# A change to a kernel

A Trainium2 kernel in raw Bass for eight cores. Each change is traced through the code before it is run; then its result is given, and at the end why.

## The inputs

From the reference program:

~~~python
D_MODEL = 1024
BATCH = 1
SEQ = 512
DEPTH = 2
DEC_BATCH = 8
DEC_SEQ = 4
PAST_LEN = 4096
PAGE_SIZE = 128
N_EVEN = (DEPTH + 1) // 2
N_ODD = DEPTH // 2
D_A = D_MODEL // 2
CONV_W = 31
D_B = D_MODEL // 2
POOL_WINDOWS = (2, 4, 8, 16)
N_POOL_GROUPS = len(POOL_WINDOWS)
POOL_G = D_B // N_POOL_GROUPS
MAX_WIN = max(POOL_WINDOWS)
D_C = D_MODEL
H_C = 8
DH_C = D_C // H_C
CHUNK = 128
D_FF = 4 * D_MODEL
N_MOD = 6
EPS = 1e-6
kernel_name = "hybrid_conv_pool_gmlp_decoder_step"
_drawn_inputs = setup_inputs
def setup_inputs(seed: int = 0) -> dict:
    key = jax.random.key(seed)
    ks = iter(jax.random.split(key, 40))
    f32 = jnp.float32
    nrm = lambda shape, s: jax.random.normal(next(ks), shape, f32) * s
    gain = lambda shape: 1.0 + nrm(shape, 0.1)
    return {
        "x_prompt": nrm((BATCH, SEQ, D_MODEL), 1.0),
        "x_sample": nrm((DEC_BATCH, DEC_SEQ, D_MODEL), 1.0),
        "c_prompt": nrm((BATCH, D_MODEL), 1.0),
        "c_sample": nrm((DEC_BATCH, D_MODEL), 1.0),
        "state_conv": nrm((N_EVEN, DEC_BATCH, CONV_W - 1, D_A), 0.5),
        "state_pool": nrm((N_EVEN, DEC_BATCH, MAX_WIN - 1, D_B), 1.0),
        "w_ada": nrm((DEPTH, D_MODEL, N_MOD * D_MODEL), 0.5 * D_MODEL ** -0.5),
        "b_ada": nrm((DEPTH, N_MOD * D_MODEL), 0.1),
        "g_mix": gain((DEPTH, D_MODEL)),
        "g_ffn": gain((DEPTH, D_MODEL)),
        "w_in_ab": nrm((N_EVEN, D_MODEL, 2 * D_A + D_B), D_MODEL ** -0.5),
        "w_dw": nrm((N_EVEN, CONV_W, D_A), CONV_W ** -0.5),
        "b_dw": nrm((N_EVEN, D_A), 0.02),
        "g_conv_ln": gain((N_EVEN, D_A)),
        "b_conv_ln": nrm((N_EVEN, D_A), 0.02),
        "w_pool": nrm((N_EVEN, N_POOL_GROUPS, POOL_G, POOL_G), POOL_G ** -0.5),
        "s_pool": gain((N_EVEN, D_B)),
        "w_out_ab": nrm((N_EVEN, D_A + D_B, D_MODEL), (D_A + D_B) ** -0.5),
        "w_in_c": nrm((N_ODD, D_MODEL, 2 * D_C), D_MODEL ** -0.5),
        "g_v_ln": gain((N_ODD, D_C)),
        "b_v_ln": nrm((N_ODD, D_C), 0.02),
        "w_spatial": nrm((N_ODD, H_C, CHUNK, CHUNK), CHUNK ** -0.5),
        "b_spatial": gain((N_ODD, H_C, CHUNK)),
        "w_out_c": nrm((N_ODD, D_C, D_MODEL), D_C ** -0.5),
        "w_ffn1": nrm((DEPTH, D_MODEL, D_FF), D_MODEL ** -0.5),
        "w_ffn2": nrm((DEPTH, D_FF, D_MODEL), D_FF ** -0.5),
        "g_final": gain((D_MODEL,)),
    }
def setup_inputs(seed=0):
    import zlib
    import numpy as np
    out = dict(_drawn_inputs(seed))
    spreads = {}
    factors = {'b_dw': 8.0, 'g_conv_ln': 3.177, 'b_conv_ln': 23.103, 'b_v_ln': 2.96, 's_pool': 2.822}
    for name, (base, spread) in spreads.items():
        noise = np.random.default_rng([zlib.crc32(name.encode()), seed]).standard_normal(out[name].shape)
        drawn = base * np.exp(spread * noise) if base else spread * noise
        out[name] = __import__('jax').numpy.asarray(drawn.astype(out[name].dtype))
    for name, factor in factors.items():
        out[name] = (out[name] * factor).astype(out[name].dtype)
    return out
~~~

## The kernel

This version passes the check below. Parts that the changes do not touch are left out, as marked.

~~~python
from contextlib import ExitStack
import numpy as np
import concourse.bass as bass
from concourse import mybir
ALU = mybir.AluOpType
ACT = mybir.ActivationFunctionType
F32 = mybir.dt.float32
F32R = mybir.dt.float32r
CORES = 8
P = 128
D = 1024
KT = D // P
SEQ, BATCH_S, SEQ_S = 512, 8, 4
PROMPT_CORES = SEQ // P
ROLES = (0, 4, 1, 5, 2, 6, 3, 7)
CORE_OF = [ROLES.index(role) for role in range(CORES)]
SEQS = BATCH_S // (CORES - PROMPT_CORES)
DA = D // 2
AT = DA // P
TAPS = 31
HIST = TAPS - 1
# ... lines 22 to 27 stand in the diff
EPS = 1e-6
NMOD = 6
SH1, SC1, GT1, SH2, SC2, GT2 = range(NMOD)
KINDS = {SH1: 0, SC1: 1, SH2: 2, SC2: 3}
HALO = 32
SPLIT = 32
CONDS = 32
# ... lines 35 to 37 left out
GROUPS = 4
GW = D // GROUPS
BANK = 512
BLOCK = 2 * D
PITCH = BLOCK + 64
ROWS = 2 * P
RING = 11
AHEAD = 3
HALVES = 4
DVE_TILES = AT - 2
# ... lines 48 to 52 left out
V_BADA = 4 * KT
V_BDW = V_BADA + 2 * len(KINDS) * KT
V_WDW = V_BDW + AT
V_GCLN = V_WDW + TAPS * AT
V_BCLN, V_SPOOL = V_GCLN + AT, V_GCLN + 2 * AT
# ... lines 58 to 61 left out
C_SEL = 0
# ... lines 63 to 67 left out
C_ALL = C_HIST + 2 * P
N_X, N_HALO, N_CONV, N_FFN0, N_ODD, N_V, N_FFN1, N_FINAL = range(8)
class Own:
    def __init__(self, eng, sem):
        self.eng, self.sem, self.n = eng, sem, 0
    def step(self, instruction):
        instruction.then_inc(self.sem, 1)
        self.n += 1
    def after(self):
        self.eng.wait_ge(self.sem, self.n)
def transposed_behind(order):
    return {order.index(("ffn2", layer, q, 0)) - 2: q for layer in (order[0][1],) for q in range(QUARTERS)}
def ffn_order(layer):
    steps = [("ffn1", 0), ("ffn1", 1), ("ffn2", 0), ("ffn1", 2), ("ffn2", 1), ("ffn1", 3), ("ffn2", 2), ("ffn2", 3)]
    return [(name, layer, q, c) for name, q in steps for c in range(4)]
def stream_order():
    def ada(layer, *kinds):
        return [("ada", layer, i, c) for i in kinds for c in range(4)]
# ... lines 86 to 99 stand in the diff
    uses = [(("ada", 0, SC1), "F1"), (("xt", N_X, 0), "T0"), (("xt", N_X, 1), "T1"), (("ada", 0, SH1), "Y"),
            ("halo_t", "F0"),
            ("in_ab", "F0"), ("in_ab_halo", "Y"), ("in_pool", "F1"),
            ("a_t", "T1"), ("a_halo_t", "F0"), ("conv_pe", "F0"), ("pool_d", "F1"),
            ("pool_mix", "Y"), (("ada", 0, SH2), "T1"), ("conv_t", "T0"), (("ada", 0, SC2), "F1"),
            ("conv_n", "F0"), (("ada", 0, GT1), "T1"), ("out_ab", "Y"), (("gate", 0, GT1), "F1"),
            (("ada", 0, GT2), "F0"), (("ada", 1, SH1), "F1"),
            (("xt", N_FFN0, 0), "T0"), (("xt", N_FFN0, 1), "T1"), (("gate", 0, GT2), "Y")]
    def ffn(layer):
        f, t = (lambda q: (("f", layer, q), f"F{q % 2}")), (lambda q: [(("ft", layer, q, b), f"T{b}") for b in range(2)])
        return [f(0), f(1), *t(0), (("ffn", layer), "Y"), f(2), *t(1), f(3), *t(2), *t(3)]
    uses += ffn(0)
    uses += [("g_v", "F1"), (("ada", 1, SC1), "F0"), ("b_v", "F1"), (("xt", N_ODD, 0), "T0"), (("xt", N_ODD, 1), "T1"),
             ("g_final", "Y"), (("ada", 1, GT1), "F1"),
# ... lines 114 to 121 stand in the diff
        count[region] = count.get(region, 0) + 1
    return of
USE_OF = psum_uses()
def last_block(name):
    if name == "out_ab":
        return BLOCK_OF[(name, OUT_AB_ORDER[-1])]
    if name in ("in_ab", "in_v", "in_u", "out_c"):
        return BLOCK_OF[(name, 3)]
    if name == "in_ab_halo":
# ... lines 131 to 136 stand in the diff
        return BLOCK_OF[("ffn1", *name[1:], 3)]
    if name[0] == "ffn":
        return BLOCK_OF[("ffn2", name[1], QUARTERS - 1, 3)]
    return None
def full_counts():
    count, of = {}, {}
    for name, (region, _) in USE_OF.items():
        if last_block(name) is None:
# ... lines 145 to 157 left out
FIRST, SECOND_BANK = slice(0, BANK), slice(BANK, D)
GATED = ("out_ab", ("ffn", 0), "out_c", ("ffn", 1))
XN_OF = {n: i for i, n in enumerate((N_X, N_HALO, N_CONV, N_FFN0, N_ODD, N_FFN1))}
def decoder_step(nc, I, O):
    ctx = ExitStack()
    with ctx:
        def sb(name, shape, dt=F32, where=ctx):
            return where.enter_context(nc.sbuf_tensor(name, shape, dt))
        def sem(name):
            return ctx.enter_context(nc.semaphore(name))
        raw = sb("raw", [P, RING, BLOCK])
# ... lines 169 to 171 left out
        xn = sb("xn", [P, D])
# ... lines 173 to 175 left out
        gates = sb("gates", [P, 2, D])
        gate_rows = sb("gate_rows", [P, 2, GW])
# ... lines 178 to 182 left out
        slot = sb("slot", [P, C_ALL])
        cT = sb("cT", [P, KT, CONDS])
# ... lines 185 to 200 left out
        with ExitStack() as zone:
            r = sb("r", [P, 2, D], where=zone)
            ft_hi = sb("ft_hi", [P, KT, P], F32R, where=zone)
            ft_lo = sb("ft_lo", [P, KT, P], F32R, where=zone)
            u = sb("u", [P, D], where=zone)
            v = sb("v", [P, D], where=zone)
        rows = broad[0:1, :, :]
        conv_n = acc.rearrange("p j c -> p (j c)")
        pool_diag = gates.rearrange("p g (n c) -> p (g n) c", c=P)
        affine, affine_sig = sig.rearrange("p (j t) -> p j t", j=AT), d
        c_rows = early[:, E_C:E_C + 2 * KT].rearrange("p (k v) -> p k v", v=2)
        vec, ident = early[:, E_VEC:E_VEC + V_ALL], early[:, E_IDENT:E_IDENT + P]
        hist_halo = slot[:, C_HIST:C_HIST + 2 * P].rearrange("p (v n) -> p v n", v=2)
        g_v, b_v, g_final = [broad[:, i, :] for i in range(3)]
        psum = ctx.enter_context(nc.psum_tensor("psum", [P, 8, BANK], F32))
        region = {"F0": psum[:, 0:2, :], "F1": psum[:, 2:4, :], "T0": psum[:, 4:5, :], "T1": psum[:, 5:6, :],
                  "Y": psum[:, 6:8, :]}
        raw_full = [sem(f"raw_full{i}") for i in range(RING)]
        psum_full = {n: sem(f"psum_full_{n}") for n in region}
        psum_free = {n: sem(f"psum_free_{n}") for n in region}
        block_used, hi_ready = sem("block_used"), sem("hi_ready")
        lo_ready = sem("lo_ready")
        early_loaded, x_loaded, halo_loaded = sem("early_loaded"), sem("x_loaded"), sem("halo_loaded")
        slot_loaded = sem("slot_loaded")
        rows_loaded, hist_loaded, bias_loaded = sem("rows_loaded"), sem("hist_loaded"), sem("bias_loaded")
        pool_w_loaded, ws_loaded = sem("pool_w_loaded"), sem("ws_loaded")
        const_ready, zeroed, ws_masked = sem("const_ready"), sem("zeroed"), sem("ws_masked")
        dve_step, act_step = sem("dve_step"), sem("act_step")
# ... lines 229 to 234 stand in the diff
        piece_made, piece_hi, piece_lo = sem("piece_made"), sem("piece_hi"), sem("piece_lo")
        sig_ready, tok_ready, a_ready, conv_step = sem("sig_ready"), sem("tok_ready"), sem("a_ready"), sem("conv_step")
        diag_ready, diag_used = sem("diag_ready"), sem("diag_used")
        pool_diag_ready, pool_diag_used = sem("pool_diag_ready"), sem("pool_diag_used")
        d_ready, affine_ready = sem("d_ready"), sem("affine_ready")
        relu_ready, square_ready = sem("relu_ready"), sem("square_ready")
        u_ready, v_ready, y_ready = sem("u_ready"), sem("v_ready"), sem("y_ready")
        out_ready = [sem(f"out_ready{b}") for b in range(2)]
        y_stored, state_stored, v_stored = sem("y_stored"), sem("state_stored"), sem("v_stored")
        def at(name):
            return region[USE_OF[name][0]]
        def full(eng, name):
            n = last_block(name)
            if n is None:
                eng.wait_ge(psum_full[USE_OF[name][0]], FULL_OF[name])
            else:
                eng.wait_ge(block_used, n + 1)
        def raw_landed(eng, n):
            eng.wait_ge(raw_full[n % RING], 16 * (n // RING + 1))
        def parts_ready(eng, s, half):
            eng.wait_ge(lo_ready, 2 * s + half + 1)
        def freed(name):
            return psum_free[USE_OF[name][0]]
        def wide(ap):
            return ap.rearrange("p b n -> p (b n)")
        block = ctx.enter_context(nc.Block())
        @block.sync
        def _(sp):
            def slot_free(n):
                before = n - RING
                if before < 0:
                    return
                if ORDER[before] in SPLIT_OF and ORDER[before][0] not in ("in_ab", "in_pool"):
                    parts_ready(sp, SPLIT_OF[ORDER[before]], 1)
                else:
                    sp.wait_ge(block_used, before + 1)
            def stream(lo, hi):
                for n in range(lo, hi):
                    slot_free(n)
                    sp.dma_start(raw[:, n % RING, :], I["stream"][n, :, 0:BLOCK]).then_inc(raw_full[n % RING], 16)
            sp.dma_start(early[:, :], I["early"]).then_inc(early_loaded, 16)
            stream(0, 1)
            sp.dma_start(x[:, :], I["x"]).then_inc(x_loaded, 16)
            stream(1, 2)
            sp.dma_start(x_halo[:, :], I["x_halo"]).then_inc(halo_loaded, 16)
            stream(2, RING)
            sp.dma_start(slot[:, :], I["slot"]).then_inc(slot_loaded, 16)
            sp.wait_ge(zeroed, 2)
            sp.dma_start(hist[0:LOADED, :], I["hist"]).then_inc(hist_loaded, 16)
            stream(RING, RING + 3)
            for g in range(GROUPS):
                sp.dma_start(gate_bias[32 * g:32 * g + 2, :, :], I["gate_bias"][g]).then_inc(bias_loaded, 16)
            sp.dma_start(w_pool[:, :, :], I["w_pool"]).then_inc(pool_w_loaded, 16)
# ... lines 288 to 298 stand in the diff
        @block.gpsimd
        def _(pool):
            g = nc.gpsimd
            g.memset(cT[:, :, :], 0.0).then_inc(const_ready, 1)
            g.memset(eps[:, :], EPS).then_inc(const_ready, 1)
            g.memset(ones[:, :], 1.0).then_inc(const_ready, 1)
            g.memset(hist[:, :], 0.0).then_inc(zeroed, 1)
# ... lines 306 to 314 left out
            g.dma_start(O["state"][0:LOADED, :], hist[0:LOADED, :]).then_inc(state_stored, 16)
            g.dma_start(O["state"][LOADED:LOADED + TAIL, :], hist[P - TAIL:P, :]).then_inc(state_stored, 16)
            g.dma_start(O["state_halo"], hist_halo[:, :, :]).then_inc(state_stored, 16)
# ... lines 318 to 321 left out
            g.dma_start(O["v"], v[0:LOADED, :]).then_inc(v_stored, 16)
        @block.tensor
        def _(pe):
            def take(name):
                r_name, n = USE_OF[name]
                if n:
                    pe.wait_ge(psum_free[r_name], n)
                return region[r_name]
            def give(name, mm):
                mm.then_inc(psum_full[USE_OF[name][0]], 1)
            def piece_ready(name):
                pe.wait_ge(piece_lo, PIECE_OF[name] + 1)
            def transposes(name, src, rows_in):
                out = take(name)
                for i, ap in enumerate(src):
                    mm = nc.tensor.transpose(out[0:ap.shape[1], 0, i * rows_in:(i + 1) * rows_in], ap,
# ... lines 338 to 343 left out
            def broadcast(name, i):
                out = take(name)
                for b in range(2):
                    mm = nc.tensor.matmul(out[:, b, :], ones[:, :], rows[:, i, b * BANK:(b + 1) * BANK], start=True, stop=True)
                give(name, mm)
            def ada(layer, i, lo=0, hi=4):
                out = take(("ada", layer, i)) if lo == 0 else at(("ada", layer, i))
                for c in range(lo, hi):
                    n = BLOCK_OF[("ada", layer, i, c)]
                    raw_landed(pe, n)
                    for kk in range(2):
                        k = 2 * c + kk
# ... lines 356 to 362 stand in the diff
                out = take(("gate", layer, i))
                pe.wait_ge(gate_rows_ready, n + 1)
                for grp in (0, 2, 1, 3):
                    if grp == 1:
                        pe.wait_ge(gate_half, n + 1)
                    part = slice(32 * grp, 32 * grp + 32)
                    mm = nc.tensor.matmul(out[:, grp // 2, grp % 2 * GW:(grp % 2 + 1) * GW], slot[part, C_SEL:C_SEL + P],
                                          gate_rows[part, n % 2, :], start=True, stop=True, skip_group_check=True)
# ... lines 371 to 376 stand in the diff
                for half in range(2):
                    parts_ready(pe, s, half)
                    n = (2 * s + half) % HALVES
                    w = (w_hi[:, n, :], w_lo[:, n, :])
                    for piece in range(2):
                        b, kk = (half, piece) if by_bank else (piece, half) if banks == 2 else (0, 2 * half + piece)
                        for i, (a, c) in enumerate(((0, 0), (0, 1), (1, 0))):
                            mm = nc.tensor.matmul(out[:, b, :], act[a][:, k0 + kk, :], w[c][:, piece * BANK:(piece + 1) * BANK],
                                                  start=(first and kk == 0 and i == 0),
                                                  stop=(last and kk == 4 // banks - 1 and i == 2), skip_group_check=True)
                    if half == 0:
                        mm.then_inc(half_used, 1)
                    elif signal:
                        mm.then_inc(block_used, 1)
            def halo_product(name, out, k0, parts, first, last):
# ... lines 392 to 394 left out
                for kk in range(kts):
                    for grp in range(GROUPS):
                        mm = nc.tensor.matmul(out[32 * grp:32 * grp + 32, 0:parts * P], h_halo[:, k0 + kk, :], w[:, kk, grp],
                                              start=(first and kk == 0), stop=(last and kk == kts - 1), skip_group_check=True)
                mm.then_inc(block_used, 1)
# ... lines 400 to 405 left out
            def ffn(layer, norm):
# ... lines 407 to 457 left out
            def convolve(lo, hi):
                for tap in range(lo, hi):
                    first = HALO - HIST + tap
                    for bank, tile, matrix, n, ready, used in (
# ... lines 462 to 464 left out
                        mm = nc.tensor.matmul(conv[:, bank, 0:P], matrix[:, tap % n, :], a_ext[:, tile, first:first + P],
                                              start=(tap == 0), stop=(tap == TAPS - 1), skip_group_check=True)
                        if tap < TAPS - 1:
                            mm.then_inc(used, 1)
# ... lines 469 to 474 left out
            for i in range(AT):
                cols = slice(DA + i * P, DA + (i + 1) * P)
                nc.tensor.matmul(out[:, 0, i * P:(i + 1) * P], hist[:, cols], slot[:, C_BAND + i * P:C_BAND + (i + 1) * P],
                                 start=True, stop=False, skip_group_check=True)
                mm = nc.tensor.matmul(out[:, 0, i * P:i * P + REACH], hist_halo[:, 1, :],
                                      slot[:, C_BAND_HALO + i * REACH:C_BAND_HALO + (i + 1) * REACH], start=False, stop=True,
                                      skip_group_check=True)
# ... lines 482 to 486 left out
            for i in range(AT):
                mm = nc.tensor.matmul(out[:, 0, i * P:(i + 1) * P], w_pool[:, i, :], d[:, i, :], start=True, stop=True,
                                      skip_group_check=True)
# ... lines 490 to 498 left out
            for bank in range(2):
                for j in range(AT):
                    mm = nc.tensor.transpose(out_n[:, bank, j * P:(j + 1) * P], conv_n[:, j * P:(j + 1) * P], ident)
# ... lines 502 to 535 left out
            for i in range(HEADS):
                mm = nc.tensor.matmul(out[:, i // 4, i % 4 * P:(i % 4 + 1) * P], ws_t[:, i, :], v[:, i * P:(i + 1) * P],
                                      start=True, stop=True, skip_group_check=True)
            give("spatial", mm)
            gate(1, GT1, 2)
            ada(1, SH2, 0, 3)
            pe.wait_ge(y_ready, 1)
            for b in range(2):
                transposes(("yt", b), [u[:, k * P:(k + 1) * P] for k in range(4 * b, 4 * b + 4)], P)
            ada(1, SH2, 3, 4)
            piece_ready(("yt", 1))
            projection("out_c", (h_hi, h_lo))
# ... lines 548 to 556 stand in the diff
            sc = nc.scalar
            def half_hi(name, half):
                n, s = BLOCK_OF[name], SPLIT_OF[name]
                if s >= 2 and half == 0:
                    act.wait_ge(half_used, s - 1)
                elif s >= 2:
                    act.wait_ge(block_used, SPLITS[s - 2] + 1)
                raw_landed(act, n)
                sc.activation(w_hi[:, (2 * s + half) % HALVES, :], raw[:, n % RING, half * D:(half + 1) * D], ACT.Copy)\
# ... lines 566 to 575 left out
            def std(norm):
                rows_in = HALO if norm == N_HALO else P
                act.wait_ge(var_ready, STD_OF[norm] + 1)
                sc.activation(stat[0:rows_in, norm, 15:16], stat[0:rows_in, norm, 14:15], ACT.Sqrt,
                              bias=eps[0:rows_in, :]).then_inc(std_ready, 1)
# ... lines 581 to 586 left out
            def made_hi(dst, src, name):
                if name in MADE_OF:
                    act.wait_ge(piece_made, MADE_OF[name] + 1)
                sc.activation(dst, src, ACT.Copy).then_inc(piece_hi, 1)
            def norm_pieces_hi(layer, norm, sh, sc_):
# ... lines 592 to 595 left out
                for k in range(4, KT):
                    for c, (lo, hi) in enumerate(((0, SPLIT), (SPLIT, P))):
                        own.step(sc.activation(h[:, k, lo:hi], at(name)[:, 0, k % 4 * P + lo:k % 4 * P + hi], ACT.Identity,
                                               bias=shift[:, k, c:c + 1], scale=scale[:, k, c:c + 1]))
# ... lines 600 to 608 left out
            def copy_out(dst, name, signal=None):
                full(act, name)
                sc.activation(dst, wide(at(name)), ACT.Copy).then_inc(freed(name), 1)
            def ffn_hi(layer, lo, hi):
                for name in ffn_order(layer)[lo:hi]:
                    weights_hi(name)
            def diagonals(lo, hi):
                for tap in range(lo, hi):
# ... lines 617 to 619 left out
                    sc.activation(diag[:, tap % ACT_DIAGS, :], ident, ACT.Copy, scale=vec[:, w:w + 1]).then_inc(diag_ready, 1)
            def ffn(layer):
                order = ffn_order(layer)
                behind = transposed_behind(order)
                for n in range(len(order)):
# ... lines 625 to 628 left out
                    if name == "ffn1" and c == 3:
                        f = ("f", layer, q)
                        full(act, f)
                        if layer or q >= 2:
                            before = (layer, q - 2) if q >= 2 else (layer - 1, q + 2)
                            act.wait_ge(psum_full["T1"], FULL_OF[("ft", *before, 1)])
                        elif q == 0:
                            act.wait_ge(state_stored, 16 * 3)
                        sc.activation(r[:, q % 2, :], wide(at(f)), ACT.Relu).then_inc(relu_ready, 1)
                        act.wait_ge(relu_ready, layer * QUARTERS + q + 1)
                        act.sem_inc(freed(f), 1)
                        sc.activation(r[:, q % 2, :], r[:, q % 2, :], ACT.Square).then_inc(square_ready, 1)
# ... lines 641 to 643 left out
            sc.activation(c_sig[:, :, :], c_rows[:, :, :], ACT.Sigmoid).then_inc(c_sigmoid, 1)
# ... lines 645 to 655 left out
            sc.activation(sig[:, :], at("in_ab")[:, 1, :], ACT.Sigmoid).then_inc(sig_ready, 1)
            sc.activation(sig_halo[:, :], at("in_ab_halo")[:, 0, P:2 * P], ACT.Sigmoid).then_inc(sig_ready, 1)
# ... lines 658 to 663 left out
            sc.activation(a_ext[:, :, 0:HALO], at("a_halo_t")[:, 0, 0:AT * HALO].rearrange("p (j t) -> p j t", j=AT),
                          ACT.Copy).then_inc(a_ready, 1)
# ... lines 666 to 670 left out
            sc.activation(d[:, :, :], at("pool_d")[:, 0, :].rearrange("p (j t) -> p j t", j=AT), ACT.Copy).then_inc(d_ready, 1)
# ... lines 672 to 688 left out
            for j in range(AT):
                sc.activation(affine_sig[:, j, :], at("conv_n")[:, 0, j * P:(j + 1) * P], ACT.Sigmoid,
                              bias=vec[:, V_BCLN + j:V_BCLN + j + 1], scale=vec[:, V_GCLN + j:V_GCLN + j + 1])\
# ... lines 692 to 708 left out
            copy_out(g_final, "g_final")
            four_hi("in_v")
            four_hi("in_u")
            std(N_V)
            full(act, "in_u")
            sc.activation(u[:, :], wide(at("in_u")), ACT.Copy).then_inc(u_ready, 1)
            act.wait_ge(u_ready, 1)
            act.sem_inc(freed("in_u"), 1)
            copy_out(gates[:, 0, :], ("gate", 1, GT1))
            psum_pieces_hi(h_hi, [("yt", 0), ("yt", 1)])
# ... lines 719 to 728 stand in the diff
                cols = slice(b * BANK, (b + 1) * BANK)
                own.step(sc.activation(xn[:, cols], x[:, cols], ACT.Square, scale=D ** -0.5, accum_out=squares[b]))
                own.after()
                if b == 0:
                    own.step(sc.activation(with_eps, squares[0], ACT.Identity, bias=eps[:, :]))
            own.after()
            sc.activation(stat[:, N_FINAL, 15:16], squares[1], ACT.Sqrt, bias=with_eps).then_inc(added_ready, 1)
# ... lines 736 to 741 stand in the diff
            dv = nc.vector
            def half_lo(name, half):
                n, s = BLOCK_OF[name], SPLIT_OF[name]
                dve.wait_ge(hi_ready, 2 * s + half + 1)
                buf = (2 * s + half) % HALVES
                dv.tensor_tensor(w_lo[:, buf, :], raw[:, n % RING, half * D:(half + 1) * D],
                                 w_hi[:, buf, :].bitcast(F32), ALU.subtract).then_inc(lo_ready, 1)
            def weights_lo(name):
                for half in range(2):
                    half_lo(name, half)
# ... lines 752 to 762 left out
            def mean_square(norm, rows_in=P):
                joined(norm, 2, rows_in)
                mean, var, out = [stat[0:rows_in, norm, i:i + 1] for i in (12, 13, 14)]
                dv.scalar_tensor_tensor(out, mean, mean, var, ALU.mult, ALU.add).then_inc(var_ready, 1)
            def variance(norm, halves):
                moments(norm, halves)
                joined(norm, len(halves))
                dv.tensor_copy(stat[:, norm, 14:15], stat[:, norm, 13:14]).then_inc(var_ready, 1)
# ... lines 771 to 778 left out
            def normalise(norm, dst, src, rows_in=P):
                dv.tensor_scalar(dst, src, inverse_root(norm, rows_in), None, ALU.mult).then_inc(xn_ready, 1)
            def modulation(layer, i):
                name, kind = ("ada", layer, i), KINDS[i]
                full(dve, name)
                own.after()
                dv.transpose(mod_t.rearrange("p k c -> p (k c)"), at(name)[:, 0, 0:GW]).then_inc(freed(name), 1)
                dve.wait_ge(freed(name), USE_OF[name][1] + 1)
                dst = mod[:, layer, kind]
                bias = vec[:, V_BADA + (layer * len(KINDS) + kind) * KT:][:, 0:KT].unsqueeze(2).broadcast_to([P, KT, 2])
# ... lines 789 to 794 left out
            def gate(layer, i, n):
                name = ("ada", layer, i)
                full(dve, name)
                dv.tensor_tensor(gate_rows[:, n % 2, :], at(name)[:, 0, 0:GW], gate_bias[:, n, :], ALU.add)\
                  .then_inc(gate_rows_ready, 1)
                dve.wait_ge(gate_rows_ready, n + 1)
                dve.sem_inc(freed(name), 1)
# ... lines 802 to 818 left out
            def piece(dst_lo, src, dst_hi, name):
                dve.wait_ge(piece_hi, PIECE_OF[name] + 1)
                return dv.tensor_tensor(dst_lo, src, dst_hi.bitcast(F32), ALU.subtract).then_inc(piece_lo, 1)
            def norm_pieces_lo(norm):
                for b in range(2):
                    k = slice(4 * b, 4 * b + 4)
                    piece(h_lo[:, k, :], h[:, k, :], h_hi[:, k, :], (norm, b))
            def psum_pieces_lo(lo, hi, names):
                for b, name in enumerate(names):
                    k = slice(4 * b, 4 * b + 4)
                    piece(lo[:, k, :].rearrange("p k t -> p (k t)"), at(name)[:, 0, :],
                          hi[:, k, :].rearrange("p k t -> p (k t)"), name)
                    dve.wait_ge(piece_lo, PIECE_OF[name] + 1)
                    dve.sem_inc(freed(name), 1)
# ... lines 833 to 839 stand in the diff
                    out = wide(at(name))
                    own.step(dv.tensor_tensor(xn[:, cols], out[:, cols], gates[:, n % 2, cols], ALU.mult))
                product(FIRST)
                own.after()
                add(FIRST)
                full(dve, name)
                product(SECOND_BANK)
# ... lines 847 to 852 stand in the diff
            def ffn(layer):
                order = ffn_order(layer)
                behind = transposed_behind(order)
                for n in range(len(order)):
                    if n in behind:
                        q = behind[n]
                        lo, hi = (h_lo, h_hi) if q == QUARTERS - 1 else (ft_lo, ft_hi)
                        psum_pieces_lo(lo, hi, [("ft", layer, q, b) for b in range(2)])
                    if n + AHEAD < len(order):
                        weights_lo(order[n + AHEAD])
# ... lines 863 to 866 left out
            dv.tensor_tensor(cT[:, :, 0:2], c_rows[:, :, :], c_sig[:, :, :], ALU.mult).then_inc(c_silu, 1)
# ... lines 868 to 891 left out
            dv.tensor_tensor(h_halo[:, :, :], at("halo_t")[:, 0, 0:KT * HALO].rearrange("p (k t) -> p k t", k=KT), scale,
                             ALU.mult).then_inc(freed("halo_t"), 1)
            modulation(0, SH1)
            own.after()
            for b in range(2):
                ks = slice(4 * b, 4 * b + 4)
                for c, lo, hi in sides:
                    late = mod[:, 0, KINDS[SH1], ks, c:c + 1].broadcast_to([P, 4, hi - lo])
# ... lines 900 to 903 left out
            dv.tensor_tensor(h_halo[:, :, :], h_halo[:, :, :], shift, ALU.add).then_inc(halo_made, 1)
# ... lines 905 to 915 left out
            for i, (past, _, mask, sigmoid, name, cols) in enumerate(parts):
                dve.wait_ge(sig_ready, i + 1)
                dv.tensor_tensor(sigmoid[:, :], at(name)[:, 0, 0:cols], sigmoid[:, :], ALU.mult).then_inc(freed(name), 1)
                dve.wait_ge(freed(name), USE_OF[name][1] + 1)
                dv.scalar_tensor_tensor(past, sigmoid[:, :], mask, past, ALU.mult, ALU.add).then_inc(tok_ready, 1)
            half_lo(("in_pool", 1), 1)
            def convolve(lo, hi):
                for tap in range(lo, hi):
                    for j in range(DVE_TILES):
                        n = tap * DVE_TILES + j
                        src = a_ext[:, j, HALO - HIST + tap:HALO - HIST + tap + P]
# ... lines 927 to 938 left out
            for i, (_, past, mask, _, _, cols) in enumerate(parts):
                dv.scalar_tensor_tensor(past, at("in_pool")[:, i, 0:cols], mask, past, ALU.mult, ALU.add).then_inc(tok_ready, 1)
# ... lines 941 to 946 left out
            bias = vec[:, V_BDW + DVE_TILES:V_BDW + AT].unsqueeze(2).broadcast_to([P, AT - DVE_TILES, P])
            dv.tensor_tensor(acc[:, DVE_TILES:, :], at("conv_pe")[:, :, 0:P], bias, ALU.add).then_inc(conv_step, 1)
# ... lines 949 to 953 left out
            dv.tensor_scalar(conv_n[:, :], at("conv_t")[:, 0, :], stat[:, N_CONV, 12:13], inverse_root(N_CONV),
                             ALU.subtract, ALU.mult).then_inc(xn_ready, 1)
# ... lines 956 to 959 left out
            for j in range(AT):
                gain, bias = vec[:, V_GCLN + j:V_GCLN + j + 1], vec[:, V_BCLN + j:V_BCLN + j + 1]
# ... lines 962 to 965 left out
            dv.tensor_tensor(h[:, 0:AT, :], affine[:, :, :], affine_sig[:, :, :], ALU.mult).then_inc(piece_made, 1)
# ... lines 967 to 970 left out
            dve.wait_ge(bias_loaded, 16 * GROUPS)
# ... lines 972 to 996 left out
            dv.tensor_tensor(v[:, :], v[:, :], b_v, ALU.add).then_inc(v_ready, 1)
            full(dve, "spatial")
            dve.wait_ge(u_ready, 1)
            for i in range(HEADS):
                cols = slice(i * P, (i + 1) * P)
                own.step(dv.scalar_tensor_tensor(u[:, cols], at("spatial")[:, i // 4, i % 4 * P:(i % 4 + 1) * P],
                                                 slot[:, C_BS + i:C_BS + i + 1], u[:, cols], ALU.add, ALU.mult))
            own.after()
# ... lines 1005 to 1007 left out
            four_lo("out_c")
            modulation(1, SH2)
            gated_add("out_c", 2)
            normalise(N_FFN1, xn[:, :], x[:, :])
            modulation(1, SC2)
            modulated(1, N_FFN1, SH2, SC2)
            norm_pieces_lo(N_FFN1)
# ... lines 1015 to 1021 stand in the diff
            rstd = inverse_root(N_FINAL)
            dve.sem_inc(rstd_ready, 1)
            dv.scalar_tensor_tensor(xn[:, FIRST], x[:, FIRST], rstd, g_final[:, FIRST], ALU.mult, ALU.mult)\
              .then_inc(out_ready[0], 1)
def build_program():
    nc = bass.Bass("TRN2", target_bir_lowering=False)
    ins = {"stream": [len(ORDER), P, PITCH], "early": [P, E_ALL], "x": [P, D], "x_halo": [HALO, D], "slot": [P, C_ALL],
           "rows": [1, 3, D], "hist": [LOADED, D],
           "gate_bias": [GROUPS, 2, 4, GW], "w_pool": [P, AT, P], "ws_t": [P, HEADS, P]}
    outs = {"y": [P, D], "state": [LOADED + TAIL, D], "state_halo": [P, 2, P], "v": [LOADED, D]}
    I = {n: nc.dram_tensor(f"in_{n}", s, F32, kind="ExternalInput").ap() for n, s in ins.items()}
# ... lines 1033 to 1043 stand in the diff
        b = w["w_in_ab"][0][ROWS * c:ROWS * (c + 1), 0:D]
    elif kind == "in_pool":
        return w["w_in_ab"][0][4 * P * c:4 * P * (c + 1), D:].reshape(4, P, DA).transpose(1, 0, 2).reshape(P, BLOCK)
    elif kind == "in_v":
        b = w["w_in_c"][0][ROWS * c:ROWS * (c + 1), D:]
    elif kind == "in_u":
        b = w["w_in_c"][0][ROWS * c:ROWS * (c + 1), 0:D]
    elif kind == "ffn1":
        _, layer, q, _ = name
        b = w["w_ffn1"][layer][ROWS * c:ROWS * (c + 1), q * D:(q + 1) * D]
    elif kind == "ffn2":
        _, layer, q, _ = name
# ... lines 1056 to 1085 left out
def kernel(**inputs):
    from concourse.bass_utils import run_bass_kernel_spmd
    w = {n: np.asarray(a) for n, a in inputs.items()}
    f32 = np.float32
    stream = np.zeros((len(ORDER), P, PITCH), f32)
    for n, name in enumerate(ORDER):
        stream[n, :, 0:BLOCK] = weight_block(w, name)
    b_ada = w["b_ada"].reshape(2, NMOD, D)
    vec = np.ascontiguousarray(np.concatenate(
        [by_channel(w["g_mix"]), by_channel(w["g_ffn"]),
# ... lines 1096 to 1102 stand in the diff
    b_spatial = w["b_spatial"][0].T
    maps = []
    for core in ROLES:
        x, x_halo = np.zeros((P, D), f32), np.zeros((HALO, D), f32)
        hist, hist_halo = np.zeros((LOADED, D), f32), np.zeros((HALO, D), f32)
        slot = slot_constants(core)
        if core < PROMPT_CORES:
# ... lines 1110 to 1112 left out
            c_rows = np.repeat(w["c_prompt"], 2, axis=0)
# ... lines 1114 to 1143 left out
        for at in (0, SECOND):
# ... lines 1145 to 1151 left out
~~~

## The check

Each version is built for the chip and then run in the instruction-level simulator with its race detector on. The run must end, and the outputs must be finite and agree with the reference within bounds. A version can fail by a data race, a semaphore race, a deadlock, NaN or inf, wrong values, a read of memory that it has not written, or a refusal by the build. The simulator fills memory that was never written with NaN and refuses most reads of bytes that still belong to an earlier tile.

## Change 1, to the kernel above

~~~diff
--- before.py
+++ after.py
@@ -22,6 +22,7 @@
 PHIST = 15
 WINDOWS = (2, 4, 8, 16)
 REACH = max(WINDOWS)
+LATE = 3
 FF = 4 * D
 QUARTERS = FF // D
 HEADS = 8
@@ -86,14 +87,15 @@
     def four(name):
         return [(name, c) for c in range(4)]
     gate0, gate1, shift1, ffn0 = ada(0, GT1), ada(1, GT1), ada(1, SH1), ffn_order(0)
+    late = [("late", c) for c in range(LATE)]
     out_ab = [("out_ab", c) for c in OUT_AB_ORDER]
     return [*ada(0, SC1, SH1), *four("in_ab"), ("in_pool", 0), ("in_pool", 1), *ada(0, SH2, SC2), *gate0[:1],
             *out_ab[:2], *gate0[1:], *out_ab[2:], *ada(0, GT2), *shift1[:2], *ffn0[:2], *shift1[2:], *ffn0[2:],
             *ada(1, SC1), *gate1[:2], *four("in_v")[:2], *gate1[2:], *four("in_v")[2:], *four("in_u"), *ada(1, SH2),
-            *four("out_c"), *ada(1, SC2), *ada(1, GT2), *ffn_order(1)]
+            *four("out_c"), *ada(1, SC2), *ada(1, GT2)[:1], *ffn_order(1), *late]
 ORDER = stream_order()
 BLOCK_OF = {name: n for n, name in enumerate(ORDER)}
-SPLITS = [n for n, name in enumerate(ORDER) if name[0] != "ada"]
+SPLITS = [n for n, name in enumerate(ORDER) if name[0] not in ("ada", "late")]
 SPLIT_OF = {ORDER[n]: s for s, n in enumerate(SPLITS)}
 BY_BANK = (("out_ab", OUT_AB_ORDER[-1]), ("out_c", 3), *[("ffn2", layer, QUARTERS - 1, 3) for layer in range(2)])
 def psum_uses():
@@ -114,8 +116,9 @@
              ("in_v", "F0"), ("in_u", "F1"), ("spatial", "F0"), (("gate", 1, GT1), "Y"), (("ada", 1, SH2), "F1"),
              (("yt", 0), "T0"), (("yt", 1), "T1"), ("out_c", "Y"),
              (("ada", 1, SC2), "F0"), (("xt", N_FFN1, 0), "T0"), (("xt", N_FFN1, 1), "T1"),
-             (("ada", 1, GT2), "F1"), (("gate", 1, GT2), "Y")]
+             (("ada", 1, GT2), "F1")]
     uses += ffn(1)
+    uses += [("late", "F0"), ("late_gate", "F1")]
     count, of = {}, {}
     for name, region in uses:
         of[name] = (region, count.get(region, 0))
@@ -131,6 +134,8 @@
         return BLOCK_OF[("in_ab", 3)]
     if name == "in_pool":
         return BLOCK_OF[("in_pool", 1)]
+    if name == ("ada", 1, GT2):
+        return BLOCK_OF[(*name, 0)]
     if name[0] == "ada":
         return BLOCK_OF[(*name, 3)]
     if name[0] == "f":
@@ -229,6 +234,8 @@
         c_sigmoid, c_silu = sem("c_sigmoid"), sem("c_silu")
         var_ready, std_ready, xn_ready = sem("var_ready"), sem("std_ready"), sem("xn_ready")
         gate_rows_ready, gate_half = sem("gate_rows_ready"), sem("gate_half")
+        late_full, late_rows, late_gate = sem("late_full"), sem("late_rows"), sem("late_gate")
+        late_second, sum_copied = sem("late_second"), sem("sum_copied")
         halo_made, half_used, x_added, mod_ready = sem("halo_made"), sem("half_used"), sem("x_added"), sem("mod_ready")
         scaled = sem("scaled")
         added_ready, rstd_ready = sem("added_ready"), sem("rstd_ready")
@@ -288,11 +295,14 @@
             sp.dma_start(rows[:, :, :], I["rows"]).then_inc(rows_loaded, 16)
             stream(RING + 3, 2 * RING)
             sp.dma_start(ws_t[:, :, :], I["ws_t"]).then_inc(ws_loaded, 16)
-            stream(2 * RING, len(ORDER))
-            for b in range(2):
-                sp.wait_ge(out_ready[b], 1)
-                cols = slice(b * BANK, (b + 1) * BANK)
-                sp.dma_start(O["y"][:, cols], xn[:, cols]).then_inc(y_stored, 16)
+            stream(2 * RING, len(ORDER) - 1)
+            n = len(ORDER) - 1
+            slot_free(n)
+            for half, landed in enumerate((raw_full[n % RING], late_second)):
+                cols = slice(half * D, (half + 1) * D)
+                sp.dma_start(raw[:, n % RING, cols], I["stream"][n, :, cols]).then_inc(landed, 16)
+            sp.wait_ge(out_ready[0], 1)
+            sp.dma_start(O["y"][:, FIRST], xn[:, FIRST]).then_inc(y_stored, 16)
             sp.wait_ge(y_stored, 16 * 2)
             sp.wait_ge(state_stored, 16 * 3)
             sp.wait_ge(v_stored, 16)
@@ -356,7 +366,7 @@
                         for grp in range(GROUPS):
                             src = kk * D + grp * GW
                             mm = nc.tensor.matmul(out[32 * grp:32 * grp + 32, 0, 0:GW], cT[:, k, :],
-                                                  raw[:, n % RING, src:src + GW], start=(k == 0), stop=(k == KT - 1),
+                                                  raw[:, n % RING, src:src + GW], start=(k == 0), stop=(k == KT - 1 or (layer, i, k) == (1, GT2, 1)),
                                                   skip_group_check=True)
                     mm.then_inc(block_used, 1)
             def gate(layer, i, n):
@@ -371,6 +381,44 @@
                     if grp == 2:
                         mm.then_inc(gate_half, 1)
                 give(("gate", layer, i), mm)
+            def late_ada():
+                out, out_gate = take("late"), take("late_gate")
+                def rows(n, k, half, src, width, first=False):
+                    for grp in range(GROUPS):
+                        at_ = src + grp * width
+                        mm = nc.tensor.matmul(out[32 * grp:32 * grp + 32, half, 0:P], cT[:, k, :],
+                                              raw[:, n % RING, at_:at_ + P], start=first, stop=(k == KT - 1),
+                                              skip_group_check=True)
+                    return mm
+                def spread(half):
+                    pe.wait_ge(late_rows, half + 1)
+                    for grp in range(GROUPS):
+                        part = slice(32 * grp, 32 * grp + 32)
+                        mm = nc.tensor.matmul(out_gate[:, half, grp * P:(grp + 1) * P], slot[part, C_SEL:C_SEL + P],
+                                              gate_rows[part, 1, half * P:(half + 1) * P], start=True, stop=True,
+                                              skip_group_check=True)
+                    mm.then_inc(late_gate, 1)
+                n = BLOCK_OF[("late", 0)]
+                raw_landed(pe, n)
+                for kk in range(2):
+                    for half in range(2):
+                        mm = rows(n, 2 + kk, half, kk * D + half * P, GW, kk == 0)
+                mm.then_inc(block_used, 1)
+                n = BLOCK_OF[("late", 1)]
+                raw_landed(pe, n)
+                for kk in range(4):
+                    mm = rows(n, 4 + kk, 0, kk * BANK, P)
+                mm.then_inc(late_full, 1)
+                n = BLOCK_OF[("late", 2)]
+                raw_landed(pe, n)
+                for kk in range(2):
+                    rows(n, 4 + kk, 1, kk * BANK, P)
+                spread(0)
+                pe.wait_ge(late_second, 16)
+                for kk in range(2, 4):
+                    mm = rows(n, 4 + kk, 1, kk * BANK, P)
+                mm.then_inc(late_full, 1)
+                spread(1)
             def product(name, out, k0, act, first, last, signal=True):
                 s, by_bank = SPLIT_OF[name], name in BY_BANK
                 banks = out.shape[1]
@@ -548,9 +596,8 @@
             ada(1, SC2)
             ada(1, GT2, 0, 1)
             norm_transposes(N_FFN1, xn)
-            ada(1, GT2, 1, 4)
-            gate(1, GT2, 3)
             ffn(1, N_FFN1)
+            late_ada()
         @block.scalar
         def _(act):
             own = Own(act, act_step)
@@ -719,10 +766,13 @@
             four_hi("out_c")
             added_std(2, N_FFN1)
             norm_pieces_hi(1, N_FFN1, SH2, SC2)
-            ffn_hi(1, 0, 1)
-            copy_out(gates[:, 1, :], ("gate", 1, GT2))
-            ffn_hi(1, 1, AHEAD)
+            ffn_hi(1, 0, AHEAD)
             ffn(1)
+            sum_ = wide(at(("ffn", 1)))
+            act.wait_ge(half_used, SPLIT_OF[ORDER[last_block(("ffn", 1))]] + 1)
+            sc.activation(xn[:, FIRST], sum_[:, FIRST], ACT.Copy).then_inc(sum_copied, 1)
+            full(act, ("ffn", 1))
+            sc.activation(xn[:, SECOND_BANK], sum_[:, SECOND_BANK], ACT.Copy).then_inc(sum_copied, 1)
             squares, with_eps = [stat[:, N_FINAL, i:i + 1] for i in (14, 17)], stat[:, N_FINAL, 18:19]
             for b in range(2):
                 act.wait_ge(x_added, 2 * len(GATED) - 1 + b)
@@ -736,6 +786,8 @@
             act.wait_ge(rstd_ready, 1)
             act.wait_ge(scaled, 1)
             sc.activation(xn[:, SECOND_BANK], u[:, SECOND_BANK], ACT.Copy, scale=stat[:, N_FINAL, 16:17]).then_inc(out_ready[1], 1)
+            act.wait_ge(out_ready[1], 1)
+            act.dma_start(O["y"][:, SECOND_BANK], xn[:, SECOND_BANK]).then_inc(y_stored, 16)
         @block.vector
         def _(dve):
             own = Own(dve, dve_step)
@@ -833,7 +885,7 @@
             def add(cols):
                 dv.tensor_tensor(x[:, cols], x[:, cols], xn[:, cols], ALU.add).then_inc(x_added, 1)
             def gated_add(name, n):
-                gate_name = (("gate", 0, GT1), ("gate", 0, GT2), ("gate", 1, GT1), ("gate", 1, GT2))[n]
+                gate_name = (("gate", 0, GT1), ("gate", 0, GT2), ("gate", 1, GT1))[n]
                 dve.wait_ge(freed(gate_name), USE_OF[gate_name][1] + 1)
                 dve.wait_ge(half_used, SPLIT_OF[ORDER[last_block(name)]] + 1)
                 def product(cols):
@@ -847,6 +899,24 @@
                 own.after()
                 add(SECOND_BANK)
                 dve.sem_inc(freed(name), 1)
+            def late_gated_add():
+                gate_ = wide(at("late_gate"))
+                def rows(half):
+                    cols = slice(half * P, (half + 1) * P)
+                    dve.wait_ge(late_full, half + 1)
+                    dv.tensor_tensor(gate_rows[:, 1, cols], at("late")[:, half, 0:P], gate_rows[:, 1, cols], ALU.add)\
+                      .then_inc(late_rows, 1)
+                def product(half, cols):
+                    dve.wait_ge(sum_copied, half + 1)
+                    dve.wait_ge(late_gate, half + 1)
+                    own.step(dv.tensor_tensor(xn[:, cols], gate_[:, cols], xn[:, cols], ALU.mult))
+                    own.after()
+                rows(0)
+                product(0, FIRST)
+                rows(1)
+                add(FIRST)
+                product(1, SECOND_BANK)
+                add(SECOND_BANK)
             def ffn_lo(layer, lo, hi):
                 for name in ffn_order(layer)[lo:hi]:
                     weights_lo(name)
@@ -1015,7 +1085,7 @@
             gate(1, GT2, 3)
             ffn_lo(1, 0, AHEAD)
             ffn(1)
-            gated_add(("ffn", 1), 3)
+            late_gated_add()
             dve.wait_ge(x_added, 2 * len(GATED))
             dve.wait_ge(v_stored, 16)
             dv.tensor_tensor(u[:, SECOND_BANK], x[:, SECOND_BANK], g_final[:, SECOND_BANK], ALU.mult).then_inc(scaled, 1)
@@ -1033,11 +1103,21 @@
     O = {n: nc.dram_tensor(f"out_{n}", s, F32, kind="ExternalOutput").ap() for n, s in outs.items()}
     decoder_step(nc, I, O)
     return nc
+def halves_by_group(a):
+    return a.reshape(*a.shape[:-1], 2, GROUPS, P).swapaxes(-3, -2).reshape(*a.shape[:-1], D)
 def weight_block(w, name):
     kind, c = name[0], name[-1]
+    if kind == "late" and c:
+        b = w["w_ada"][1][D // 2:, GT2 * D:(GT2 + 1) * D][:, (c - 1) * BANK:c * BANK]
+        return b.reshape(4, P, BANK).transpose(1, 0, 2).reshape(P, BLOCK)
+    if kind == "late":
+        b = halves_by_group(w["w_ada"][1][ROWS:2 * ROWS, GT2 * D:(GT2 + 1) * D])
+        return b.reshape(2, P, D).transpose(1, 0, 2).reshape(P, BLOCK)
     if kind == "ada":
         _, layer, i, _ = name
         b = w["w_ada"][layer][ROWS * c:ROWS * (c + 1), i * D:(i + 1) * D]
+        if (layer, i) == (1, GT2):
+            b = halves_by_group(b)
         if i in KINDS:
             b = b.reshape(ROWS, KT, GROUPS, 32).transpose(0, 2, 1, 3).reshape(ROWS, D)
     elif kind == "in_ab":
@@ -1096,7 +1176,7 @@
          *[by_channel(b_ada[layer, i]) for layer in range(2) for i in KINDS],
          *[by_channel(w[n][0]) for n in ("b_dw", "w_dw", "g_conv_ln", "b_conv_ln", "s_pool")]], axis=1))
     rows = np.ascontiguousarray(np.stack([w["g_v_ln"][0], w["b_v_ln"][0], w["g_final"]]).reshape(1, 3, D))
-    bias = np.stack([b_ada[layer, i] for layer in range(2) for i in (GT1, GT2)]).reshape(4, GROUPS, GW)
+    bias = np.stack([*b_ada[0, [GT1, GT2]], b_ada[1, GT1], halves_by_group(b_ada[1, GT2])]).reshape(4, GROUPS, GW)
     gate_bias = np.ascontiguousarray(np.repeat(bias.transpose(1, 0, 2)[:, None], 2, axis=1))
     w_pool = np.ascontiguousarray(w["w_pool"][0].transpose(1, 0, 2))
     spatial = w["w_spatial"][0].transpose(2, 0, 1)
~~~

### Trace

1. The diff, hunk by hunk.
- `LATE = 3`; `ORDER` keeps one block of `ada(1, GT2)` and ends with `("late", 0..2)`; `SPLITS` leaves them out.
- `psum_uses`: `("gate", 1, GT2)` leaves Y; "late" takes F0 (banks 0, 1) and "late_gate" takes F1 (banks 2, 3). `last_block` gets a case for `("ada", 1, GT2)`.
- New semaphores: `late_full`, `late_rows`, `late_gate`, `late_second`, `sum_copied`.
- SP sends the last block in two halves and stores only the first half of y.
- PE: `stop` at k == 1 for GT2; `late_ada` is added, with `rows` and `spread`; `gate(1, GT2, 3)` is removed.
- ACT: the gate copy goes; two copies of the ffn sum to `xn` are added; the second y store is issued here.
- DVE: `late_gated_add` replaces `gated_add(("ffn", 1), 3)`.
- Host: `halves_by_group`, late blocks, permuted bias.

2. Column layout. `halves_by_group` puts column half*512 + grp*128 + j at grp*256 + half*128 + j. Block 0 of GT2 writes 256 columns per group, so `gate_rows[32*grp.., 1, half*P + j]` holds column half*512 + grp*128 + j. Late 0 reads `kk*D + half*P + grp*GW`, the same column. Late 1 and 2 hold natural columns 0..511 and 512..1023 for k = 4..7, read at `kk*BANK + grp*P`. `spread` writes `out_gate[:, half, grp*P:(grp+1)*P]`, column half*512 + grp*128. The bias is permuted likewise. Closed: values and indices agree.

3. Accumulation. k = 0, 1 go to the GT2 region and reach `gate_rows` with the bias. Late 0 uses `first` at kk == 0 (k = 2) separately in banks 0 and 1, for each 32-partition group. One `start` per bank × quadrant, then k = 3..7 without it. `rows(half)` on DVE adds the sum to `gate_rows`. All eight k tiles are counted once.

4. Ring. The last block n has `before = n - 11`, which lies in the 32 ffn blocks, so SP waits `lo_ready`. The first half increments `raw_full[n % RING]`, the second `late_second`. PE reads kk = 0, 1 (columns 0..1023) after `raw_landed` and kk = 2, 3 after `pe.wait_ge(late_second, 16)`. Late 1 and 2 do not increment `block_used`, but nothing later waits for them. Closed.

5. PSUM claims. "late" in F0 follows `("f", 1, 2)`, and "late_gate" in F1 follows `("f", 1, 3)`; ACT increments `freed(f)` for each. `("ffn", 1)` in Y now follows "out_c", freed by `dve.sem_inc(freed(name), 1)`. `full` for GT2 waits block 0 + 1, which `ada(1, GT2, 0, 1)` gives. No stuck wait.

6. Could the late handshake deadlock? PE: late_full 1, `spread(0)` waits late_rows 1, then late_full 2, then `spread(1)` waits late_rows 2. DVE: `rows(0)` waits late_full 1, `product(0)` waits late_gate 1, `rows(1)` waits late_full 2. ACT supplies `sum_copied` 1 and 2 from `half_used` and `block_used`, without any DVE late step. The chain is acyclic.

7. Readers against PE banks. ACT reads bank 6 after `half_used` while PE may write bank 7, since the last ffn2 block is in `BY_BANK`. DVE `rows(0)` reads bank 0 while PE writes bank 1; `product(0)` reads bank 2 while PE writes bank 1 or 3. No cross-engine conflict. Each DVE tensor op has only one PSUM input.

8. `xn` and stores. ACT writes `xn[:, FIRST]` after the PE product, which follows the PE transposes of `xn`. The DVE product waits `sum_copied`, then `own.after()`, then `add`. ACT squares into `xn` only after `x_added` 7 and 8. The second y store waits `out_ready[1]`; SP waits for the full 32 of `y_stored`. Closed.

9. Now PE against itself in `spread`, compared with `gate`. The retained function runs `for grp in (0, 2, 1, 3)` into `out[:, grp // 2, ...]`: group 0 to the first bank, group 2 to the second, then `pe.wait_ge(gate_half, n + 1)` before group 1 returns to the first. Groups 1 and 3 again go to different banks. Each operand pair is `slot[part, ...]` and `gate_rows[part, ...]` with `part = slice(32 * grp, 32 * grp + 32)`, so K = 32 and each group is its own row tile of the array.

10. `spread(0)` by hand: grp 0 uses partitions 0..31 and writes bank 2, columns 0..127; grp 1 uses partitions 32..63 and writes bank 2, columns 128..255; grp 2 and grp 3 write bank 2, columns 256..511. Every output covers all 128 partitions, hence the same four quadrants. Between the four there is no wait; the only increment is `mm.then_inc(late_gate, 1)` after the last. `spread(1)` does the same in bank 3.

11. Is PE program order enough? The Trainium skill's PSUM page says different row tiles cannot access one PSUM bank at the same time, that software must synchronise them, and that two such writes to one bank × quadrant raise the collision even though matmuls are issued in order. Its TensorE page says matmuls on different row groups run concurrently, starting about 4 ns apart, each streaming 128 columns here. Groups 0 and 1 thus overlap in bank 2. Disjoint columns do not help, because the conflict is per bank. The only wait in `spread`, on `late_rows`, comes before the loop. The suspicion stands.

12. Could the other new matmuls share this fault? `rows` in `late_ada` uses `cT[:, k, :]`, all 128 contraction partitions, and places groups in different column tiles. These may share a bank on disjoint partitions. Only `spread` is affected.

13. Weighing. Data layout, ring, counts and handshakes close. The remaining fault is four unsynchronised row-tile writes into one bank, in both calls of `spread`, reached on every schedule. It is a PSUM bank conflict, first met at grp 1 of `spread(0)`. The forecast is a data race report, with the residual chance that the check's detector does not model row tiles.

Verdict before the run: it fails with a data race (chance of passing: 10 in 100).

### Result

The version failed with a data race.

~~~text
PsumBankConflict: PSUM bank conflict (core 0): PE WRITE(psum) and the earlier PE WRITE(psum) both use PSUM bank 2, partitions 0-31, and nothing orders them: the earlier instruction is PE instruction #1726 and engine PE is only synchronized with PE instructions through #1717. PSUM collision: two Tensor Engine matmuls from different row tiles (stationary operands at SBUF partitions 0 and 32, tiling mode 32x128) write the same PSUM bank quadrant (partitions 0-127 and 0-127) without ordering. The PE array runs different row tiles of one tiling mode concurrently; on trn2 this is NRT error 1004 (PSUM_COLLISION) at 4 or more fp32 columns per matmul and silently wrong sums at 1-2 columns.
Prior Instruction I-2522 :  PE Matmult out=[dt.float32@psum_set+1024:[[4096, 128], [1, 128]]] in=[dt.float32@gate_rows_set+256:[[512, 32], [1, 128]], dt.float32@slot_set:[[970, 32], [1, 128]]] start_tensor_calc=True stop_tensor_calc=True tile_size=(32, 128) tile_position=(0, 0) 
Current Instruction I-2523 :  PE Matmult out=[dt.float32@psum_set+1152:[[4096, 128], [1, 128]]] in=[dt.float32@gate_rows_set+16640:[[512, 32], [1, 128]], dt.float32@slot_set+31040:[[970, 32], [1, 128]]] start_tensor_calc=True stop_tensor_calc=True tile_size=(32, 128) tile_position=(32, 0) 
~~~

## Trying a fix

Steps 10 and 11 found this: I-2522 and I-2523 are groups 0 and 1 of `spread(0)`, row tiles (0, 0) and (32, 0), both writing bank 2. Each group needs a completion wait on its predecessor, in both halves; `late_gate` can carry it if DVE waits for multiples of `GROUPS`.

~~~diff
--- before.py
+++ after.py
@@ -394,9 +394,11 @@
                     pe.wait_ge(late_rows, half + 1)
                     for grp in range(GROUPS):
+                        if grp:
+                            pe.wait_ge(late_gate, GROUPS * half + grp)
                         part = slice(32 * grp, 32 * grp + 32)
                         mm = nc.tensor.matmul(out_gate[:, half, grp * P:(grp + 1) * P], slot[part, C_SEL:C_SEL + P],
                                               gate_rows[part, 1, half * P:(half + 1) * P], start=True, stop=True,
                                               skip_group_check=True)
-                    mm.then_inc(late_gate, 1)
+                        mm.then_inc(late_gate, 1)
                 n = BLOCK_OF[("late", 0)]
                 raw_landed(pe, n)
@@ -909,5 +911,5 @@
                 def product(half, cols):
                     dve.wait_ge(sum_copied, half + 1)
-                    dve.wait_ge(late_gate, half + 1)
+                    dve.wait_ge(late_gate, GROUPS * (half + 1))
                     own.step(dv.tensor_tensor(xn[:, cols], gate_[:, cols], xn[:, cols], ALU.mult))
                     own.after()
~~~

PE waits for counts 1, 2, 3 and then 5, 6, 7, so no two row tiles are in flight in bank 2 or bank 3. DVE waits for 4 and 8. Count 5 comes only after `late_rows` 2, which DVE gives after its wait for 4, so no increment races and no cycle arises. The remaining risk is a fault elsewhere that the first error hid, such as the new `xn` copies or the numbers; it looks modest. Chance of passing: 82 in 100.

The patched version passed the check.

The run confirms that the conflict is gone and that no further fault appears in the check; the patched version was not run on a chip. The patch cures the fault: `late_gate` now orders the four row tiles of each `spread`. It gives up their overlap within a bank. Because PE runs these waits in program order, they also hold back the PE instructions that follow them. "Each group needs a completion wait on its predecessor" is too wide: group 0 has none, and separate banks would also do.

## Why change 1 failed

The deciding rule comes from the Trainium skill's PSUM page: different row tiles may not access one PSUM bank at the same time, and software must order them. Before the change, the last gate went through `gate`, whose alternating banks and `gate_half` wait protected it. A chip would be harmed too: at 128 fp32 columns per matmul, that page gives a PSUM collision, reported as an error.

The trace in hindsight. Steps 9 to 11 decided it: the comparison with `gate`, the recount of banks and columns in `spread(0)`, and the row-tile rule.

Step 7 is false in "`product(0)` reads bank 2 while PE writes bank 1 or 3". Bank 3 is written by `spread(1)`, which waits for `late_rows` 2. DVE gives that count in `rows(1)`, issued after the `own.after()` of `product(0)`, so of these two only bank 1 can be written meanwhile.

The result settles the doubt in step 13 whether the detector models row tiles: it does.

To carry over. When matmuls with fewer than 128 contraction rows run in different row tiles, list the bank and quadrants that each one writes, and require separate banks, a completion wait or an explicit drain between any two row tiles of one tiling mode that write the same bank and quadrant. Disjoint columns and PE issue order are not enough.
